# A change to a kernel

A Trainium2 kernel in Tile for eight cores. Each change is traced through the code before it is run; then its result is given, and at the end why.

## The inputs

From the reference program:

~~~python
D_MODEL = 2048
BATCH = 1
SEQ = 256
DEPTH = 2
CHUNK = 64
N_MIXERS = 2
HEAD_DIM = 64
N_HEADS = D_MODEL // HEAD_DIM
D_DECAY_LORA = max(32, int(round(1.8 * D_MODEL ** 0.5 / 32)) * 32)
D_AAA_LORA = max(32, int(round(1.8 * D_MODEL ** 0.5 / 32)) * 32)
D_GATE_LORA = max(32, int(round(0.6 * D_MODEL ** 0.8 / 32)) * 32)
D_FF = -(-8 * D_MODEL // (3 * 256)) * 256
Q_BLOCK = 128
RMS_EPS = 1e-6
GN_EPS = 64e-5
kernel_name = "rwkv7_fox_interleaved_hybrid"
_drawn_inputs = setup_float32
def setup_float32(seed: int = 0) -> dict:
    key = jax.random.key(0)
    ks = iter(jax.random.split(key, 40))
    D, H, N = D_MODEL, N_HEADS, HEAD_DIM
    nA = (DEPTH + N_MIXERS - 1) // N_MIXERS
    nB = DEPTH // N_MIXERS
    f32 = jnp.float32
    def nrm(shape, fan_in, scale=1.0):
        return scale * fan_in ** -0.5 * jax.random.normal(next(ks), shape, f32)
    def gain(shape):
        return 1.0 + 0.02 * jax.random.normal(next(ks), shape, f32)
    def unif(shape, lo, hi):
        return jax.random.uniform(next(ks), shape, f32, lo, hi)
    def small(shape, scale):
        return scale * jax.random.normal(next(ks), shape, f32)
    return {
        "x": jax.random.normal(next(ks), (BATCH, SEQ, D), f32),
        "a_norm_g": gain((nA, D)),
        "a_mix": unif((nA, 6, D), 0.0, 1.0),
        "a_w_rkv": nrm((nA, 3, D, D), D),
        "a_w0": unif((nA, D), -6.5, -1.5),
        "a_w1": nrm((nA, D, D_DECAY_LORA), D),
        "a_w2": nrm((nA, D_DECAY_LORA, D), D_DECAY_LORA, 0.5),
        "a_a0": small((nA, D), 0.1),
        "a_a1": nrm((nA, D, D_AAA_LORA), D),
        "a_a2": nrm((nA, D_AAA_LORA, D), D_AAA_LORA, 0.5),
        "a_g1": nrm((nA, D, D_GATE_LORA), D),
        "a_g2": nrm((nA, D_GATE_LORA, D), D_GATE_LORA),
        "a_k_k": 0.85 + small((nA, D), 0.05),
        "a_k_a": 1.0 + small((nA, D), 0.05),
        "a_r_k": small((nA, H, N), 0.1),
        "a_lnx_g": gain((nA, D)),
        "a_lnx_b": small((nA, D), 0.02),
        "a_w_o": nrm((nA, D, D), D),
        "b_norm_g": gain((nB, D)),
        "b_w_in": nrm((nB, D, 4 * D + 3 * H), D),
        "b_b_f": unif((nB, H), 1.0, 5.0),
        "b_qn_g": gain((nB, N)),
        "b_kn_g": gain((nB, N)),
        "b_on_g": gain((nB, D)),
        "b_w_o": nrm((nB, D, D), D),
        "f_norm_g": gain((DEPTH, D)),
        "f_w_gu": nrm((DEPTH, D, 2 * D_FF), D),
        "f_w_d": nrm((DEPTH, D_FF, D), D_FF),
        "final_g": gain((D,)),
    }
def setup_float32(seed=0):
    import zlib
    import numpy as np
    out = dict(_drawn_inputs(seed))
    spreads = {}
    factors = {'a_w1': 4.608,
     'a_w2': 4.52,
     'a_lnx_g': 4.463,
     'a_lnx_b': 2.922,
     'b_norm_g': 4.427,
     'b_qn_g': 8.0,
     'b_kn_g': 8.0,
     'b_on_g': 6.878,
     'f_norm_g': 2.859,
     'final_g': 2.737}
    for name, (base, spread) in spreads.items():
        noise = np.random.default_rng([zlib.crc32(name.encode()), seed]).standard_normal(out[name].shape)
        drawn = base * np.exp(spread * noise) if base else spread * noise
        out[name] = __import__('jax').numpy.asarray(drawn.astype(out[name].dtype))
    for name, factor in factors.items():
        out[name] = (out[name] * factor).astype(out[name].dtype)
    return out
def setup_inputs():
    return {k: jnp.asarray(v).astype(jnp.bfloat16) for k, v in setup_float32(0).items()}
~~~

## The kernel

This version passes the check below. Parts that the changes do not touch are left out, as marked.

~~~python
import math
import numpy as np
import ml_dtypes
import concourse.bass as bass
from concourse import mybir
F32 = mybir.dt.float32
F32R = mybir.dt.float32r
F16 = mybir.dt.float16
BF16 = mybir.dt.bfloat16
A = mybir.AluOpType
AF = mybir.ActivationFunctionType
AX = mybir.AxisListType
KAPPA = 0.5 * math.exp(-0.5)
EIGHT = ("core_a", "core_b", "hbm")
def input_shard_spec():
    e = EIGHT
    col = (None, e)
    return {
        "a_w_rkv": (None, None, None, e),
# ... lines 20 to 70 left out
(I_TRI, I_SH, I_E, I_BO, I_ST, I_IN, I_P16T, I_O16, I_O32, I_P16, I_NEG, I_ONE) = range(12)
def kernel(tc, ins, outs):
    nc = tc.nc
    V, S, P, T = nc.vector, nc.scalar, nc.gpsimd, nc.tensor
    out = outs[0]
    x = ins["x"]
# ... lines 77 to 83 left out
    import contextlib
    es = contextlib.ExitStack()
    cst = es.enter_context(tc.sbuf_pool(name="cst", bufs=1))
    wring = es.enter_context(tc.sbuf_pool(name="wring", bufs=12))
    ex = es.enter_context(tc.sbuf_pool(name="ex", bufs=1))
    wk = es.enter_context(tc.sbuf_pool(name="wk", bufs=2))
    psA = es.enter_context(tc.psum_pool(name="psA", bufs=4))
    psS = [es.enter_context(tc.psum_pool(name=f"psS{i}", bufs=2)) for i in range(2)]
    def pacc(shape, dt=F32):
        return psA.tile(shape, dt, name="acc")
    def psm(hf, shape, dt=F32):
        return psS[hf].tile(shape, dt, name=f"sm{hf}")
    es_x = contextlib.ExitStack()
    mixp = es_x.enter_context(tc.sbuf_pool(name="mixp", bufs=1))
    es_in = contextlib.ExitStack()
    xin = es_in.enter_context(tc.sbuf_pool(name="xin", bufs=1))
    D = nc.sync.dma_start
    xt = [xin.tile([128, 2048], BF16, name=f"xt{hf}") for hf in range(2)]
    gB = xin.tile([128, 2048], BF16, name="gB")
    cea = cst.tile([128, 3, 128], BF16, name="cea")
    mix96 = xin.tile([96, 128], BF16, name="mix96")
    lw = xin.tile([128, 16, 56], BF16, name="lw")
# ... lines 106 to 117 stand in the diff
    P.dma_start(out=w2a[0:96, 0:256], in_=ins["a_w2"][0])
    P.dma_start(out=w2a[0:96, 256:512], in_=ins["a_a2"][0])
    P.dma_start(out=w2a[96:97, 0:256], in_=ins["a_w0"][0:1, :])
    P.dma_start(out=w2a[96:97, 256:512], in_=ins["a_a0"][0:1, :])
    for i, ap in enumerate([ins["a_k_k"][0, :], ins["a_k_a"][0, :]]):
        P.dma_start(out=prm[:, i, :], in_=ap.partition_broadcast(128))
# ... lines 124 to 129 stand in the diff
            d = nc.sync.dma_start(out=dst, in_=src)
            if len(w_dmas) >= W:
# ... lines 132 to 137 stand in the diff
        view = src2d.rearrange("(k p) c -> p k c", p=128)[:, 8 * kh:8 * kh + 8, c0 if isinstance(c0, slice) else bass.ds(c0, n)]
        t_ = wload(lambda t_: [(t_[:, 0:8 * n].rearrange("p (k c) -> p k c", k=8), view)], W=W)
        return t_[:, 0:8 * n].rearrange("p (k c) -> p k c", k=8)
    cpk = cst.tile([128, 12, 128], BF16, name="cpk")
# ... lines 142 to 159 left out
    V.memset(mhalf[:], -0.5)
    V.memset(S0bd[:].bitcast(F32), 0.0)
    for hf in range(2):
# ... lines 163 to 168 stand in the diff
    def consts2():
        mv = mixT[:].rearrange("p (a k) -> p a k", a=6)
        for a0, c0, n in ((3, 0, 12), (4, 12, 12), (5, 24, 32)):
            P.tensor_tensor(lws[:, :, c0:c0 + n], lw[:, :, c0:c0 + n], mv[:, a0, :].unsqueeze(2).broadcast_to([128, 16, n]), A.mult)
    def consts3():
        P.tensor_copy(cr[:, 0:2, :], cea[:, 1:3, :])
        P.tensor_copy(cf[:, 2, :], cea[:, 0, :])
    def consts4():
        P.tensor_copy(cr[:, 2:4, :], cpk[:, I_SH:I_E + 1, :])
        P.tensor_copy(cf[:, 0, :], cpk[:, I_TRI, :])
        P.tensor_copy(cf[:, 1, :], cpk[:, I_BO, :])
        P.tensor_copy(cf[:, 3, :], cpk[:, I_ONE, :])
        P.tensor_copy(indr[:], ccol[:, 4:8])
        P.tensor_scalar(kah[:], prm[:, 1, :], 0.5, 0.0, A.mult, A.add)
    def params2():
        D(out=cpk[:].rearrange("p a b -> p (a b)"), in_=c_packed[:, :])
        D(out=g2[:], in_=ins["a_g2"][0].rearrange("(k p) c -> p k c", p=128))
    def params2b():
        for i, ap in enumerate([ins["a_r_k"][0].rearrange("h n -> (h n)"), ins["a_lnx_g"][0, :], ins["a_lnx_b"][0, :]]):
            D(out=prm[:, 2 + i, :], in_=ap.partition_broadcast(128))
        for hf in range(2):
            D(out=xres[hf][:], in_=x[0, bass.ds(pid * 16 + 128 * hf, 16), :].rearrange("t (g c) -> (t g) c", g=8))
        for i, ap in enumerate([ins["f_norm_g"][0, :], ins["b_norm_g"][0, :], ins["f_norm_g"][1, :], ins["final_g"][:]]):
            src = ap.rearrange("(g c) -> g c", g=8)
            D(out=gw[:, i, :], in_=bass.AP(tensor=src.tensor, offset=src.offset, ap=[[0, 16], [256, 8], [1, 256]]))
    def params3():
        D(out=selb[:], in_=c_sel[:, :])
        D(out=fxp[:, 0, :], in_=ins["b_qn_g"][0, :].partition_broadcast(128))
        D(out=fxp[:, 1, :], in_=ins["b_kn_g"][0, :].partition_broadcast(128))
        D(out=onb[:], in_=ins["b_on_g"][0, :].partition_broadcast(128))
        D(out=bfb[:], in_=ins["b_b_f"][0, :].partition_broadcast(128))
# ... lines 200 to 208 left out
    def rsqrt(dst, src, n):
        P.tensor_tensor(dst, src, mhalf[:, 0:n], A.pow)
# ... lines 211 to 216 left out
    hT = mixp.tile([128, 16, 258], F16, name="hT")
    xx = mixp.tile([128, 16, 256], F16, name="xx")
    stat = [dict(), dict()]
    def hview(hf, k):
        return hT[:, k, 2 + 128 * hf:130 + 128 * hf]
    def norm_sq(hf):
        junk = xin.tile([128, 2048], F16, name="junk")
        ss2 = xin.tile([128, 2], F32, name=f"ssx{hf}")
        for q in range(2):
            sl = slice(1024 * q, 1024 * q + 1024)
            S.activation(junk[:, sl], xt[hf][:, sl], AF.Square, accum_out=ss2[:, q:q + 1])
# ... lines 228 to 234 stand in the diff
        ss = wk.tile([128, 1], F32, name="ss")
        V.tensor_tensor(ss[:], ss2[:, 0:1], ss2[:, 1:2], A.add)
        V.tensor_scalar(ss[:], ss[:], 1.0 / 2048, 1e-6, A.mult, A.add)
        rs = wk.tile([128, 1], F32, name="rs")
        rsqrt(rs[:], ss[:], 1)
        dg = xin.tile([128, 128], F16, name=f"dg{hf}")
        V.tensor_scalar(dg[:], idh[:], rs[:], None, A.mult)
        stat[hf]["dg"] = dg
    def norm_T(hf):
        xg, dg = stat[hf]["xg"], stat[hf]["dg"]
        t0 = 2 + 128 * hf
        for q in range(4):
# ... lines 247 to 253 stand in the diff
            sl = slice(8 * q, 8 * q + 8)
            V.tensor_tensor(xx[:, sl, t0:t0 + 128], hT[:, sl, t0 + 1:t0 + 129], hT[:, sl, t0 + 2:t0 + 130], A.subtract)
    xm = [None] * 3
    def mix_tiles():
        for j in (1, 2, 0):
            xm[j] = [wring.tile([128, 2048], F16, name="w")[:].rearrange("p (k t) -> p k t", k=8) for _ in range(2)]
    def xmv(j, hf, k):
        return xm[j][k // 8][:, k % 8, 128 * hf:128 * hf + 128]
    def mix_add(j, hf):
        t0 = 128 * hf
        for q in range(2):
            v_ = xm[j][q][:, :, t0:t0 + 128]
            V.tensor_tensor(v_, v_, hT[:, 8 * q:8 * q + 8, t0 + 2:t0 + 130], A.add)
    def mix_k(hf):
        for k in range(16):
            V.tensor_scalar(xmv(1, hf, k), xx[:, k, 128 * hf:128 * hf + 128], mixT[:, 16 + k:17 + k], None, A.mult)
    def mix_v(k0, k1):
        for k in range(k0, k1):
            S.activation(xm[2][k // 8][:, k % 8, :], xx[:, k, :], AF.Copy, scale=mixT[:, 32 + k:33 + k])
    def mix_r(k0, k1):
# ... lines 274 to 279 stand in the diff
            T.matmul(lp[hf][:, 0:56], hview(hf, k), lw[:, k, :], start=(k == 0), stop=False)
    def lora_x(hf):
        for k in range(16):
            T.matmul(lp[hf][:, 0:56], xx[:, k, 128 * hf:128 * hf + 128], lws[:, k, :], start=False, stop=(k == 15))
    def lora_send(hf):
        cc = cc_holder["cc"]
        p = lp[hf]
        ls = wk.tile([128, 56], F16, name="ls")
        th = wk.tile([128, 32], F32, name="lth")
# ... lines 289 to 295 stand in the diff
    st = [dict(), dict()]
    acc3 = [None] * 3
    def proj(j, hf, wr, split=False):
        if acc3[j] is None:
            acc3[j] = pacc([128, 512])
        dst = acc3[j][:, 256 * hf:256 * hf + 256]
        st[hf]["rkv"[j]] = dst
# ... lines 303 to 310 stand in the diff
        d = st[hf]
        p = psm(hf, [128, 4, 256], F16)
        lc = wk.tile([128, 2, 8, 12], F16, name="lc")
        lg = wk.tile([128, 8, 32], F16, name="lgc")
        V.tensor_copy(lc[:], lab[hf][:, :, 0:24].rearrange("p r (j c) -> p j r c", j=2))
        P.tensor_copy(lg[:], lab[hf][:, :, 24:56])
        for q in range(2):
# ... lines 318 to 329 stand in the diff
        T.matmul(c[:, 0:256], cr[:, 0, :], th[:, 0:256], start=True, stop=True)
        T.matmul(c[:, 256:512], cr[:, 1, :], th[:, 0:256], start=True, stop=True)
        S.copy(lt[:, 2:4, :], p[:, 2:4, 0:128])
        e1 = sc.tile([128, 256], F32, name="e1")
        e2 = sc.tile([128, 256], F32, name="e2")
        e3 = sc.tile([128, 256], F32, name=f"e3{hf}")
        S.activation(e2[:], c[:, 0:256], AF.Exp, bias=ccol[:, 1:2], scale=KAPPA)
# ... lines 337 to 342 stand in the diff
        def sct(shape, dt, nm):
            return sc.tile(shape, dt, name=f"{nm}{hf}")
        e1, e2, e3 = d["e"]
        kp = d["k"]
        tha = f(d["th"][:, 256:512])
# ... lines 348 to 352 left out
        V.scalar_tensor_tensor(m[:], tha, -1.0, kah[:], A.add, A.mult)
        ss = wk.tile([128, 4], F32, name="ss4")
        V.tensor_reduce(ss[:], h4(sq[:]), AX.X, A.add)
# ... lines 356 to 359 left out
        V.scalar_tensor_tensor(k2[:], m[:], 1.0, kp, A.add, A.mult)
# ... lines 361 to 363 left out
        at = sp.tile([128, 256], F32, name="at")
        V.scalar_tensor_tensor(at[:], kk[:], -1.0, e1[:], A.mult, A.mult)
        V.scalar_tensor_tensor(kk[:], tha, 1.0, kk[:], A.add, A.mult)
# ... lines 367 to 372 stand in the diff
            sl = slice(128 * q, 128 * q + 128)
            T.transpose(p1[:, q, 1, :], f(kt[:, sl]), cf[:, 2, :])
        for q in range(2):
            sl = slice(128 * q, 128 * q + 128)
            T.transpose(p2[:, q, :], at[:, sl], cf[:, 2, :])
        for q in range(2):
            sl = slice(128 * q, 128 * q + 128)
            T.transpose(p1[:, q, 0, :], f(bt[:, sl]), cf[:, 2, :])
        ar = sct([128, 2, 2, 128], F32R, "ar")
        bk = sct([128, 2, 2, 128], F32R, "bk")
        d["ar"], d["bk"] = ar, bk
# ... lines 384 to 389 stand in the diff
        At, Ta, Tb, Tm, W = mt("At"), mt("Ta"), mt("Tb"), mt("Tm"), mt("W")
        Ak, Rb, Rk = mt("Ak"), mt("Rb"), mt("Rk")
        d["At"], d["Ak"], d["Rb"], d["Rk"] = At, Ak, Rb, Rk
        G = [slice(0, 2), slice(2, 4)]
        def evac(dst, src, e):
            (V.tensor_copy if e else S.copy)(dst, src)
        def outer(l, lc_, r_, rc):
            ps = [psm(hf, [128, 2, 128]) for _ in range(2)]
# ... lines 398 to 402 left out
        d["outer"], d["G"] = outer, G
        def grp(p_, e, lhs, rhs, extra=None):
            for i in (2 * e, 2 * e + 1):
                T.matmul(p_[:, i, :], lhs[:, i, :], rhs[:, i, :], start=True, stop=extra is None)
# ... lines 407 to 412 stand in the diff
        ps = outer(bk, 0, ar, 0)
        for e in range(2):
            V.tensor_tensor(Xt[:, G[e], :], ps[e][:], mask(I_P16T, 2), A.mult)
        for e in range(2):
            V.tensor_tensor(At[:, G[e], :], ps[e][:], mask(I_ST, 2), A.mult)
# ... lines 418 to 478 stand in the diff
        return 2 * (h % 2) + h // 2
    def scan_rv(hf, sc):
        d = st[hf]
        sp = sc
        def sct(shape, dt, nm):
            return sc.tile(shape, dt, name=f"{nm}{hf}")
        ar, bk, outer, G = d["ar"], d["bk"], d["outer"], d["G"]
        rp = d["r"]
        e3 = d["e"][2]
        ps = outer(bk, 1, ar, 0)
        for e in range(2):
            V.tensor_tensor(d["Ak"][:, G[e], :], ps[e][:], mask(I_ST, 2), A.mult)
        v16 = sct([128, 256], F16, "v16")
        S.copy(v16[:], d["v"])
        d["v16"] = v16
        if hf == 0:
            v32 = sct([128, 256], F32R, "v32")
            P.tensor_copy(v32[:], v16[:])
            d["v32"] = v32
        yield
        rkw = sp.tile([128, 256], F32, name="sq")
        P.tensor_tensor(rkw[:], d["k2"][:], prm[:, 2, :], A.mult)
        rt = sp.tile([128, 256], F32, name="m")
        V.tensor_tensor(rt[:], rp, e3[:], A.mult)
        V.tensor_tensor(rkw[:], rp, rkw[:], A.mult)
        bon = wk.tile([128, 4], F32, name=f"bon{hf}")
        V.tensor_reduce(bon[:], h4(rkw[:]), AX.X, A.add)
        p1 = psm(hf, [128, 2, 128])
        for q in range(2):
            T.transpose(p1[:, q, :], rt[:, 128 * q:128 * q + 128], cf[:, 2, :])
        S.copy(ar[:, :, 1, :], p1[:])
        bv = sct([128, 256], F32, "bv")
        P.tensor_tensor(h4(bv[:]), h4(v16[:]), bc(bon[:], 64), A.mult)
        P.tensor_tensor(bv[:], bv[:], prm[:, 4, :], A.add)
        d["bv"] = bv
        yield
        for dst, c in (("Rb", 0), ("Rk", 1)):
            ps = outer(bk, c, ar, 1)
            for e in range(2):
                V.tensor_tensor(d[dst][:, G[e], :], ps[e][:], mask(I_IN, 2), A.mult)
        yield
    def scan_out(hf, sc, y_hold):
        d = st[hf]
        def sct(shape, dt, nm):
            return sc.tile(shape, dt, name=f"{nm}{hf}")
        ar, v16, T5, At = d["ar"], d["v16"], d["T5"], d["At"]
        if hf == 1:
            state_in()
            yield
        pr = psm(hf, [128, 256])
        for h in range(4):
            sl = slice(64 * h, 64 * h + 64)
            if hf == 1:
                o = 64 * (h % 2)
                T.matmul(pr[:, sl], ar[:, h // 2, 0, :], S0bd[:, h // 2, o:o + 64], start=True, stop=False)
            T.matmul(pr[:, sl], d["Ak"][:, hx(h), :], v16[:, sl], start=(hf == 0), stop=True)
        R = sct([128, 256], F16, "R")
        S.copy(R[:], pr[:])
        yield
        pz = psm(hf, [128, 256])
        for h in range(4):
            sl = slice(64 * h, 64 * h + 64)
            T.matmul(pz[:, sl], T5[:, hx(h), :], R[:, sl], start=True, stop=True)
        U = sct([128, 256], F16, "U")
        S.copy(U[:], pz[:])
        yield
        pw = psm(hf, [128, 256])
        for h in range(4):
            sl = slice(64 * h, 64 * h + 64)
            T.matmul(pw[64:128, sl], At[0:64, hx(h), 64:128], U[0:64, sl], start=True, stop=True)
        Wz = sct([128, 256], F16, "Wz")
        S.copy(Wz[64:128, :], pw[64:128, :])
        yield
        pu = psm(hf, [128, 256])
        for h in range(4):
            sl = slice(64 * h, 64 * h + 64)
            T.matmul(pu[64:128, sl], T5[64:128, hx(h), 64:128], Wz[64:128, sl], start=True, stop=True)
        V.tensor_tensor(U[64:128, :], pu[64:128, :], U[64:128, :], A.add)
        yield
        py_ = psm(hf, [128, 256])
        for h in range(4):
            sl = slice(64 * h, 64 * h + 64)
            if hf == 1:
                o = 64 * (h % 2)
                T.matmul(py_[:, sl], ar[:, h // 2, 1, :], S0bd[:, h // 2, o:o + 64], start=True, stop=False)
            T.matmul(py_[:, sl], d["Rk"][:, hx(h), :], v16[:, sl], start=(hf == 0), stop=False)
            T.matmul(py_[:, sl], d["Rb"][:, hx(h), :], U[:, sl], start=False, stop=True)
        yt = sct([128, 256], F32, "k2")
        S.copy(yt[:], py_[:])
        if hf == 0:
            U32 = sct([128, 256], F32R, "U32")
            P.tensor_copy(U32[:], U[:])
            pst = psm(hf, [128, 2, 128])
            for q in range(2):
                sl = slice(128 * q, 128 * q + 128)
                T.matmul(pst[:, q, :], d["kt"][:, sl], d["v32"][:, sl], start=True, stop=False)
                T.matmul(pst[:, q, :], d["bt"][:, sl], U32[:, sl], start=False, stop=True)
            sraw = sc.tile([128, 2, 128], F32, name="sraw")
            S.copy(sraw[:], pst[:])
            d["sraw"] = sraw
        yield
        lt = lorT[hf]
        pg = psm(hf, [128, 256])
# ... lines 582 to 590 left out
        V.tensor_scalar(vs[:], mvr[:, :, 1:2].rearrange("p a b -> p (a b)"), 64e-5, None, A.add)
# ... lines 592 to 596 left out
        V.tensor_tensor(yt[:], yt[:], d["bv"][:], A.add)
# ... lines 598 to 600 left out
        yield
    def state_in():
        pf = psm(1, [128, 2, 2])
        for q in range(2):
            sl = slice(128 * q, 128 * q + 128)
            T.matmul(pf[:, q, :], st[0]["th"][:, sl], indr[:, 0:2], start=True, stop=False)
            T.matmul(pf[:, q, :], st[1]["th"][:, sl], indr[:, 2:4], start=False, stop=True)
# ... lines 608 to 613 left out
    def out_proj(hf, yh, wo):
        p = psm(hf, [128, 8, 128], F16)
        for q in range(2):
            T.transpose(p[:, q, :], yh[:, 128 * q:128 * q + 128], idh[:])
# ... lines 618 to 631 stand in the diff
        cc.remote_dma_broadcast_einops(rsb[hf][:], par[hf][:], remote_sem=s_,
                                       rearrange="R (S t) (g c) -> S (t g) R c", sizes={"c": 256})
        cc.wait_inc(s_, 16, acquire=[rsb[hf][:]])
    def combine(hf, gi, on_pe):
        r = rsb[hf]
        xn = wk.tile([128, 256], F32, name=f"xn{hf}")
        if on_pe:
            ps1 = psm(hf, [128, 512])
            for R in range(8):
                T.matmul(ps1[:, 0:256], idh[:], r[:, R, :], start=(R == 0), stop=(R == 7))
            V.tensor_tensor(xn[:], ps1[:, 0:256], xres[hf][:], A.add)
        else:
            s1 = wk.tile([128, 4, 256], F32, name="s1", bufs=1)
            V.tensor_tensor(s1[:], r[:, 0:4, :], r[:, 4:8, :], A.add)
            V.tensor_tensor(s1[:, 0:2, :], s1[:, 0:2, :], s1[:, 2:4, :], A.add)
            V.tensor_tensor(s1[:, 0, :], s1[:, 0, :], s1[:, 1, :], A.add)
            V.tensor_tensor(xn[:], s1[:, 0, :], xres[hf][:], A.add)
# ... lines 649 to 652 left out
        xg = wk.tile([128, 256], F32, name="xgc")
        P.tensor_tensor(xg[:], xn[:], gw[:, gi, :], A.mult)
        yield
        p = psm(hf, [128, 512])
        T.matmul(p[:, 0:1], cf[:, 1, :], ss[:], start=True, stop=True)
        s2 = wk.tile([128, 1], F32, name="ss2")
        V.tensor_scalar(s2[:], p[:, 0:1], 1.0 / 2048, 1e-6, A.mult, A.add)
        rs = wk.tile([128, 1], F32, name="rs")
        rsqrt(rs[:], s2[:], 1)
        yield xg, rs
    def xchg(hf, gi, on_pe=False):
        cc = cc_holder["cc"]
        for v_ in combine(hf, gi, on_pe):
            if v_ is None:
                yield
        xg, rs = v_
        hh = wk.tile([128, 256], F16, name="hh")
        V.tensor_scalar(hh[:], xg[:], rs[:], None, A.mult)
        yield
        p = psm(hf, [128, 8, 128], F16)
        for q in range(2):
            T.transpose(p[:, q, :], hh[:, 128 * q:128 * q + 128], idh[:])
        sd = wk.tile([128, 256], F16, name="sd")
        V.tensor_copy(sd[:].rearrange("p (q g t) -> p q t g", q=2, g=8), p[:, 0:2, :].rearrange("p q (t g) -> p q t g", g=8))
        s_ = nsem()
        cc.remote_dma_broadcast_einops(agb[hf][0][:], sd[:], remote_sem=s_, repeat="R p f -> S p R f")
        cc.wait_inc(s_, 16, acquire=[agb[hf][0][:]])
        yield
# ... lines 681 to 684 left out
    def ffn(hf, wg, wu, acts):
        for b in range(3):
            p = pacc([128, 2, 2, 128])
            M = 128
            for j in range(2):
# ... lines 690 to 692 left out
                for gu, w in ((0, wg), (1, wu)):
                    for k in range(16):
                        T.matmul(p[0:m, j, gu, :], w[c][k // 8][:, k % 8, o:o + m], hk(hf, k), start=(k == 0), stop=(k == 15))
                    yield
            a = wk.tile([128, 2, 128], F16, name=f"act{b}")
            t_ = wk.tile([128, 2, 128], F32, name="tht")
            groups = [(128, slice(0, 2))] if b < 2 else [(128, slice(0, 1)), (64, slice(1, 2))]
            for m, sl in groups:
                S.activation(t_[0:m, sl, :], p[0:m, sl, 0, :], AF.Tanh, scale=0.5)
                V.scalar_tensor_tensor(t_[0:m, sl, :], t_[0:m, sl, :], 1.0, p[0:m, sl, 0, :], A.add, A.mult)
                V.tensor_tensor(a[0:m, sl, :], t_[0:m, sl, :], p[0:m, sl, 1, :], A.mult)
            acts.append(a)
    def ffn_down(hf, acts, wd):
        for n in range(4):
            a = pacc([128, 512])
# ... lines 708 to 715 left out
    def fox_proj(hf, wi, wsm, fx):
        d = st[hf]
        pf = psm(hf, [128, 512])
# ... lines 719 to 721 left out
        S.copy(hc[:, 1, :, :].rearrange("p g (r t) -> p g r t", r=8), src[:, 1])
# ... lines 723 to 726 left out
        V.tensor_tensor(xf[:], pf[:, 0:4], bfb[:], A.add)
        al = wk.tile([128, 8], F32, name=f"al{hf}")
        S.activation(al[:], pf[:, 4:12], AF.Tanh, scale=0.5)
        V.tensor_scalar(al[:], al[:], 0.5, 0.5, A.mult, A.add)
# ... lines 731 to 735 left out
        ls = fx.tile([128, 4], F32, name=f"lsg{hf}")
        V.scalar_tensor_tensor(ls[:], xf[:], 0.0, ab[:], A.min, A.subtract)
        d["ls"] = ls
        kv = fx.tile([128, 512], F32R, name=f"kv{hf}")
        d["kv"] = kv
        d["vg"], d["qk"] = pacc([128, 512]), pacc([128, 512])
        for n, (j, p, c0) in enumerate(((1, d["qk"], 256), (2, d["vg"], 0), (0, d["qk"], 0), (3, d["vg"], 256))):
            for i in range(16):
                k = i // 8 + 2 * (i % 8)
                T.matmul(p[:, c0:c0 + 256], hc[:, k % 2, k // 2, :], wi[j][k // 8][:, k % 8, :], start=(i == 0), stop=(i == 15))
                if i == 7:
                    yield
            if n == 0:
                pc = psm(hf, [128, 512])
                T.matmul(pc[:, 0:4], cf[:, 0, :], ls[:], start=True, stop=(hf == 0))
                if hf == 1:
                    T.matmul(pc[:, 0:4], cf[:, 3, :], st[0]["ls"][:], start=False, stop=True)
# ... lines 753 to 764 left out
    def fox_post(hf, fx):
# ... lines 766 to 779 left out
        P.tensor_tensor(vh[:], t1[:, 256:512], f(kv[:, 256:512]), A.add)
        d["vh"] = vh
        s8 = wk.tile([128, 8], F32, name="s8")
        V.tensor_reduce(s8[:], h4(sq[:]), AX.X, A.add)
        V.tensor_scalar(s8[:], s8[:], 1.0 / 64, 1e-6, A.mult, A.add)
# ... lines 785 to 791 left out
        V.scalar_tensor_tensor(tg[:], tg[:], 1.0, onh[:], A.add, A.mult)
        qkh = fx.tile([128, 512], F16, name="qkh")
        V.tensor_tensor(h4(qkh[:]), h4(qkf[:]), bc(r8[:], 64), A.mult)
        yield
        pt = psm(hf, [128, 8, 128], F16)
        for q in range(4):
            T.transpose(pt[:, q, :], qkh[:, 128 * q:128 * q + 128], idh[:])
        qkT = fx.tile([128, 4, 128], F16, name=f"qkT{hf}")
        V.tensor_copy(qkT[:], pt[:, 0:4, :])
        d["qkT"] = qkT
        yield
    def fox_attn(hf, fx, hold):
# ... lines 804 to 808 left out
        ps_ = [psm(hf, [128, 2, nb, 128]) for _ in range(2)]
# ... lines 810 to 821 left out
        for h2 in range(2):
            p = ps_[h2]
            nm = wk.tile([128, 2], F32, name="nm")
            V.tensor_reduce(nm[:], p[:].rearrange("p a b c -> p a (b c)"), AX.X, A.max, negate=True)
# ... lines 826 to 828 left out
        yield
        pt = psm(hf, [128, 4, 2, 128], F16)
        for h in range(4):
            for kb in range(nb):
                T.transpose(pt[:, h, kb, :], pr[:, h, kb, :], idh[:])
        V.tensor_copy(pTs[:, :, 0:nb, :], pt[:, :, 0:nb, :])
        yield
        po = psm(hf, [128, 256])
        for h in range(4):
            sl = slice(64 * h, 64 * h + 64)
            for kb in range(nb):
                T.matmul(po[:, sl], pTs[:, h, kb, :], st[kb]["vh"][:, sl], start=(kb == 0), stop=(kb == nb - 1))
# ... lines 841 to 847 left out
        V.tensor_reduce(s4[:], h4(sq[:]), AX.X, A.add)
        V.tensor_scalar(s4[:], s4[:], 1.0 / 64, 1e-6, A.mult, A.add)
# ... lines 850 to 855 left out
        yield
    def final(hf, on_pe=False):
        cc = cc_holder["cc"]
        for v_ in combine(hf, 3, on_pe):
            if v_ is None:
                yield
        xg, rs = v_
        ob = wk.tile([128, 256], BF16, name="ob")
        V.tensor_scalar(ob[:], xg[:], rs[:], None, A.mult)
# ... lines 865 to 868 left out
        D(out=out[0, 128 * hf:128 * hf + 128, :].rearrange("(r t) (g c) -> (t g) r c", r=8, g=8), in_=fin)
        yield
    def weave(main, side, pts):
        n = 0
        for _ in main:
            n += 1
            for _ in range(pts.count(n)):
                next(side, None)
        for _ in side:
            pass
    def drain(g):
        for _ in g:
            pass
    def load_gu(l):
        g_, u_ = [], []
        for c0, n in ((0, 256), (256, 256), (512, 192)):
            for lst, base in ((g_, 0), (u_, 5632)):
                lst.append([wload_cols(ins["f_w_gu"][l], kh, pid * 704 + (base + c0), n) for kh in range(2)])
        return g_, u_
    def load_wd(l):
        r = []
        for i in range(6):
            m = 128 if i < 5 else 64
            r.append(wload(lambda t_: [(t_[0:m, :], ins["f_w_d"][l, 128 * i:128 * i + m, :])]))
        return r
    shared = [b[0][:] for b in agb] + [b[:] for b in rsb] + [b[:] for b in lab]
    with tc.collective(replica_groups=GROUPS, shared_outs=shared, sems=NS) as cc:
        cc_holder["cc"] = cc
        ET = mybir.EngineType
        ALL = {ET.PE, ET.Activation, ET.DVE, ET.Pool}
# ... lines 899 to 965 stand in the diff
        wring2 = es.enter_context(tc.sbuf_pool(name="wring2", bufs=13, reuse_waits="tile"))
        fx = es.enter_context(tc.sbuf_pool(name="fx", bufs=1, reuse_waits="tile"))
        gqk = fx.tile([128, 8, 64], F32, name="gqk")
# ... lines 969 to 976 left out
        for h in range(4):
            P.tensor_scalar(gqk[:, h, :], fxp[:, 0, :], 0.125, 0.0, A.mult, A.add)
            P.tensor_copy(gqk[:, 4 + h, :], fxp[:, 1, :])
        P.tensor_scalar(onh[:], onb[:], 0.5, 0.0, A.mult, A.add)
# ... lines 981 to 983 left out
        for j in range(3):
            D(out=wsm[:, :, j, :], in_=ins["b_w_in"][0, :, :].rearrange("(k p) c -> p k c", p=128)[:, :, bass.ds(pid * 4 + (8192 + 32 * j), 4)])
        wi = [None] * 4
        for j in (1, 2, 0, 3):
            wi[j] = [wload_cols(ins["b_w_in"][0], kh, pid * 256 + 2048 * j, 256) for kh in range(2)]
        ffn_down(0, acts, wd)
        acts = []
        weave(ffn(1, wg, wu, acts), xchg(0, 1), [5, 7, 8, 9])
        ffn_down(1, acts, wd)
        ring[0] = wring
        wg, wu = load_gu(1)
        ring[0] = wring2
# ... lines 996 to 1008 stand in the diff
            next(fb)
# ... lines 1010 to 1016 stand in the diff
        ffn_down(0, acts, wd)
        acts = []
# ... lines 1019 to 1022 stand in the diff
~~~

## The check

Each version is built for the chip and then run in the instruction-level simulator with its race detector on. The run must end, and the outputs must be finite and agree with the reference within bounds. A version can fail by a data race, a semaphore race, a deadlock, NaN or inf, wrong values, a read of memory that it has not written, or a refusal by the build. The simulator fills memory that was never written with NaN and refuses most reads of bytes that still belong to an earlier tile. Tile gives a tile its slot at its first write; tiles of one tag take their slots in the order in which the code first writes them, while other ready work may be reordered; a deadlock over slots is found when the kernel is built.

## Change 1, to the kernel above

~~~diff
--- before.py
+++ after.py
@@ -106,12 +106,13 @@
     w2a = cst.tile([97, 512], BF16, name="w2a")
     prm = cst.tile([128, 5, 256], BF16, name="prm")
     ccol = cst.tile([128, 8], F32, name="ccol")
+    D(out=xt[0][:, 0:1024], in_=x[0, 0:128, 0:1024])
+    S.dma_start(out=xt[0][:, 1024:2048], in_=x[0, 0:128, 1024:2048])
     for q in range(2):
-        D(out=xt[0][:, 1024 * q:1024 * q + 1024], in_=x[0, 0:128, 1024 * q:1024 * q + 1024])
-    S.dma_start(out=gB[:], in_=ins["a_norm_g"][0, :].partition_broadcast(128))
+        S.dma_start(out=gB[:, 1024 * q:1024 * q + 1024], in_=ins["a_norm_g"][0, 1024 * q:1024 * q + 1024].partition_broadcast(128))
     D(out=cea[:].rearrange("p a b -> p (a b)"), in_=c_early[:, :])
     D(out=mix96[:], in_=ins["a_mix"][0].rearrange("a (k c) -> (a k) c", c=128))
-    S.dma_start(out=xt[1][:], in_=x[0, 128:256, :])
+    D(out=xt[1][:], in_=x[0, 128:256, :])
     for nm, c0, n in (("a_w1", 0, 12), ("a_a1", 12, 12), ("a_g1", 24, 32)):
         D(out=lw[:, :, c0:c0 + n], in_=ins[nm][0].rearrange("(k p) c -> p k c", p=128))
     P.dma_start(out=ccol[:], in_=c_cols[:, :])
@@ -124,6 +125,10 @@
     pid = nc.sync.partition_id()
     w_dmas = []
     ring = [wring]
+    gate = [None]
+    def after(d, ins_):
+        tc.add_manual_dep(d.ins, ins_.ins.name, mybir.DependencyInfo(mybir.DependencyClass.Sync, mybir.DependencyReason.DATA),
+                          reason="let an exchange go first")
     def wload(parts, W=3):
         t_ = ring[0].tile([128, 2048], BF16, name="w")
         for dst, src in parts(t_):
@@ -132,6 +137,9 @@
                 tc.add_manual_dep(d.ins, w_dmas[-W].ins.name,
                                   mybir.DependencyInfo(mybir.DependencyClass.Sync, mybir.DependencyReason.DATA),
                                   reason="bound the weight loads in flight")
+            if gate[0] is not None:
+                after(d, gate[0])
+                gate[0] = None
             w_dmas.append(d)
         return t_
     def wload_cols(src2d, kh, c0, n, W=3):
@@ -163,6 +171,7 @@
         V.memset(lorT[hf][96:97, 0:2, :], 1.0)
     def consts1():
         V.tensor_copy(idh[:], cea[:, 0, :])
+    def consts1b():
         pm = pacc([128, 1024], BF16)
         T.transpose(pm[:, 0:96], mix96[:], cea[0:96, 0, 0:96])
         V.tensor_copy(mixT[:], pm[:, 0:96])
@@ -228,7 +237,9 @@
         stat[hf]["ss2"] = ss2
     def norm_g(hf):
         xg = xin.tile([128, 2048], F16, name=f"xg{hf}")
-        V.tensor_tensor(xg[:], xt[hf][:], gB[:], A.mult)
+        for q in range(2):
+            sl = slice(1024 * q, 1024 * q + 1024)
+            V.tensor_tensor(xg[:, sl], xt[hf][:, sl], gB[:, sl], A.mult)
         stat[hf]["xg"] = xg
     def norm_rs(hf):
         ss2 = stat[hf]["ss2"]
@@ -247,7 +258,7 @@
             p = pacc([128, 4, 128])
             for k in range(4):
                 T.matmul(p[:, k, :], xg[:, 512 * q + 128 * k:512 * q + 128 * k + 128], dg[:], start=True, stop=True)
-            (V.tensor_copy if q % 2 else S.copy)(hT[:, 4 * q:4 * q + 4, t0:t0 + 128], p[:])
+            (V.tensor_copy if q % 2 and hf == 0 else S.copy)(hT[:, 4 * q:4 * q + 4, t0:t0 + 128], p[:])
     def shift(hf):
         t0 = 128 * hf
         for q in range(2):
@@ -274,6 +285,7 @@
         for k in range(k0, k1):
             P.tensor_scalar(xm[0][k // 8][:, k % 8, :], xx[:, k, :], mixT[:, k:k + 1], 0.0, A.mult, A.add)
     lp = [None, None]
+    lsg = [None, None]
     def lora_h(hf):
         lp[hf] = psm(hf, [128, 512])
         for k in range(16):
@@ -289,7 +301,7 @@
         S.activation(ls[:, 0:12], p[:, 0:12], AF.Tanh)
         S.activation(th[:], p[:, 24:56], AF.Tanh, scale=0.5)
         V.tensor_copy(ls[:, 12:24], p[:, 12:24])
-        V.tensor_scalar(ls[:, 24:56], th[:], 0.5, 0.5, A.mult, A.add)
+        lsg[hf] = V.tensor_scalar(ls[:, 24:56], th[:], 0.5, 0.5, A.mult, A.add)
         s_ = nsem()
         cc.remote_dma_broadcast_einops(lab[hf][:], ls[:], remote_sem=s_, repeat="R p f -> S p R f")
         cc.wait_inc(s_, 16, acquire=[lab[hf][:]])
@@ -303,8 +315,12 @@
         if split:
             for k in range(16):
                 T.matmul(dst, hview(hf, k), wr[j][k // 8][:, k % 8, :], start=(k == 0), stop=False)
+                if k % 4 == 3:
+                    yield
         for k in range(16):
             T.matmul(dst, xmv(j, hf, k), wr[j][k // 8][:, k % 8, :], start=(k == 0 and not split), stop=(k == 15))
+            if k % 4 == 3:
+                yield
     def mask(i, n):
         return cpk[:, i:i + 1, :].broadcast_to([128, n, 128])
     def lora2(hf, sc):
@@ -318,12 +334,14 @@
             T.transpose(p[0:96, q, 0:128], lc[:, q, :, :], idh[:])
         lt = lorT[hf]
         V.tensor_copy(lt[0:96, 0:2, :], p[0:96, 0:2, 0:128])
+        yield
         z = psm(hf, [128, 512])
         T.matmul(z[:, 0:256], lt[0:97, 0, :], w2a[:, 0:256], start=True, stop=True)
         T.matmul(z[:, 256:512], lt[0:97, 1, :], w2a[:, 256:512], start=True, stop=True)
         th = sc.tile([128, 512], F32R, name=f"th{hf}")
         S.activation(th[:], z[:], AF.Tanh, scale=0.5)
         d["th"] = th
+        yield
         for q in range(2):
             T.transpose(p[:, 2 + q, 0:128], lg[:, 4 * q:4 * q + 4, :], idh[:])
         c = psm(hf, [128, 512])
@@ -337,6 +355,7 @@
         S.activation(e1[:], c[:, 256:512], AF.Exp, bias=ccol[:, 2:3], scale=-KAPPA)
         S.activation(e3[:], c[:, 0:256], AF.Exp, bias=ccol[:, 0:1], scale=-KAPPA)
         d["e"] = e1, e2, e3
+        yield
     def scan_inv(hf, sc):
         d = st[hf]
         sp = sc
@@ -367,6 +386,7 @@
         bt = sct([128, 256], F32R, "bt")
         V.scalar_tensor_tensor(bt[:], kk[:], 0.5, e2[:], A.mult, A.mult)
         d["k2"], d["kt"], d["bt"] = k2, kt, bt
+        yield
         p1 = psm(hf, [128, 2, 2, 128])
         p2 = psm(hf, [128, 2, 128])
         for q in range(2):
@@ -384,6 +404,7 @@
         S.copy(ar[:, :, 0, :], p2[:])
         S.copy(bk[:, 0], p1[:, 0])
         V.tensor_copy(bk[:, 1], p1[:, 1])
+        yield
         def mt(nm):
             return sct([128, 4, 128], F16, nm)
         X, Xt, X2, X2t = mt("X"), mt("Xt"), mt("X2"), mt("X2t")
@@ -407,6 +428,14 @@
                 if extra is not None:
                     T.matmul(p_[:, i, :], idh[:], extra[:, i, :], start=False, stop=True)
         id2 = idh[:].unsqueeze(1).broadcast_to([128, 2, 128])
+        def both(p_, lhs, rhs, extra=None):
+            grp(p_, 0, lhs, rhs, extra)
+            grp(p_, 1, lhs, rhs, extra)
+        def out2(dst, p_):
+            S.copy(dst[:, 0:2, :], p_[:, 0:2, :])
+            V.tensor_copy(dst[:, 2:4, :], p_[:, 2:4, :])
+        def new():
+            return psm(hf, [128, 4, 128])
         ps = outer(ar, 0, bk, 0)
         for e in range(2):
             V.tensor_tensor(X[:, G[e], :], ps[e][:], mask(I_P16, 2), A.mult)
@@ -418,61 +447,55 @@
         for e in range(2):
             P.tensor_tensor(Ta[:, G[e], :], Xt[:, G[e], :], id2, A.add)
         yield
-        pq, pqt = psm(hf, [128, 4, 128]), psm(hf, [128, 4, 128])
+        pq, pqt = new(), new()
+        both(pq, Xt, X)
+        both(pqt, X, Xt)
+        out2(X2, pq)
+        out2(X2t, pqt)
+        yield
+        pq, pqt = new(), new()
+        both(pq, X2t, X2)
+        both(pqt, X2, X2t)
+        out2(X, pq)
+        out2(Xt, pqt)
+        yield
+        p8, pt = new(), new()
+        E8 = X2t
+        both(pt, X2, Ta, Ta)
+        out2(Tb, pt)
+        both(p8, Xt, X)
         for e in range(2):
-            grp(pq, e, Xt, X)
-            grp(pqt, e, X, Xt)
-            S.copy(X2[:, G[e], :], pq[:, G[e], :])
-            V.tensor_copy(X2t[:, G[e], :], pqt[:, G[e], :])
-        yield
-        pq, pqt = psm(hf, [128, 4, 128]), psm(hf, [128, 4, 128])
+            V.tensor_tensor(E8[:, G[e], :], p8[:, G[e], :], id2, A.add)
+        yield
+        pt = new()
+        both(pt, X, Tb, Tb)
+        out2(Ta, pt)
+        yield
+        pt, pm_ = new(), new()
+        both(pm_, Ta, E8)
+        out2(Tm, pm_)
+        both(pt, E8, Ta)
+        out2(Tb, pt)
+        yield
+        pw_ = new()
+        both(pw_, At, Tm)
         for e in range(2):
-            grp(pq, e, X2t, X2)
-            grp(pqt, e, X2, X2t)
-            S.copy(X[:, G[e], :], pq[:, G[e], :])
-            V.tensor_copy(Xt[:, G[e], :], pqt[:, G[e], :])
-        yield
-        p8, pt = psm(hf, [128, 4, 128]), psm(hf, [128, 4, 128])
-        E8 = X2t
+            V.tensor_tensor(W[:, G[e], :], pw_[:, G[e], :], mask(I_O16, 2), A.mult)
+        yield
+        pm_, pt = new(), new()
+        both(pm_, Tb, W, Tm)
+        out2(X, pm_)
+        both(pt, W, Tb, Tb)
+        out2(Ta, pt)
+        yield
+        pw_ = new()
+        both(pw_, At, X)
         for e in range(2):
-            grp(pt, e, X2, Ta, Ta)
-            S.copy(Tb[:, G[e], :], pt[:, G[e], :])
-            grp(p8, e, Xt, X)
-            V.tensor_tensor(E8[:, G[e], :], p8[:, G[e], :], id2, A.add)
-        yield
-        pt = psm(hf, [128, 4, 128])
-        for e in range(2):
-            grp(pt, e, X, Tb, Tb)
-            evac(Ta[:, G[e], :], pt[:, G[e], :], e)
-        yield
-        pt, pm_ = psm(hf, [128, 4, 128]), psm(hf, [128, 4, 128])
-        for e in range(2):
-            grp(pm_, e, Ta, E8)
-            grp(pt, e, E8, Ta)
-            V.tensor_copy(Tm[:, G[e], :], pm_[:, G[e], :])
-            S.copy(Tb[:, G[e], :], pt[:, G[e], :])
-        yield
-        pw_ = psm(hf, [128, 4, 128])
-        for e in range(2):
-            grp(pw_, e, At, Tm)
-            V.tensor_tensor(W[:, G[e], :], pw_[:, G[e], :], mask(I_O16, 2), A.mult)
-        yield
-        pm_, pt = psm(hf, [128, 4, 128]), psm(hf, [128, 4, 128])
-        for e in range(2):
-            grp(pm_, e, Tb, W, Tm)
-            grp(pt, e, W, Tb, Tb)
-            evac(X[:, G[e], :], pm_[:, G[e], :], e)
-            S.copy(Ta[:, G[e], :], pt[:, G[e], :])
-        yield
-        pw_ = psm(hf, [128, 4, 128])
-        for e in range(2):
-            grp(pw_, e, At, X)
             V.tensor_tensor(W[:, G[e], :], pw_[:, G[e], :], mask(I_O32, 2), A.mult)
         yield
-        pt = psm(hf, [128, 4, 128])
-        for e in range(2):
-            grp(pt, e, W, Ta, Ta)
-            evac(Tb[:, G[e], :], pt[:, G[e], :], e)
+        pt = new()
+        both(pt, W, Ta, Ta)
+        out2(Tb, pt)
         d["T5"] = Tb
         yield
     def hx(h):
@@ -618,14 +641,16 @@
         yT = wk.tile([128, 2, 128], F16, name="yT")
         V.tensor_copy(yT[:], p[:, 0:2, :])
         for n in range(4):
-            a = pacc([128, 512])
+            a = psm(hf, [128, 512])
             for q in range(2):
                 T.matmul(a[:], yT[:, q, :], wo[q][:, 512 * n:512 * n + 512], start=(q == 0), stop=(q == 1))
             if n % 2:
                 V.tensor_copy(par[hf][:, 512 * n:512 * n + 512], a[:])
             else:
                 S.copy(par[hf][:, 512 * n:512 * n + 512], a[:])
+            yield
         scatter(hf)
+        yield
     def scatter(hf):
         cc = cc_holder["cc"]
         s_ = nsem()
@@ -899,67 +924,91 @@
         wr = [None] * 3
         wr[1] = [wload_cols(ins["a_w_rkv"][0, 1], kh, 0, 256, W=6) for kh in range(2)]
         wr[2] = [wload_cols(ins["a_w_rkv"][0, 2], kh, 0, 256, W=6) for kh in range(2)]
+        mix_tiles()
+        es_m = contextlib.ExitStack()
+        es_m.enter_context(tc.manual_schedule(engines=ALL))
+        V.memset(hT[:, :, 1:2], 0.0)
+        consts1()
+        consts3()
+        norm_sq(0)
+        norm_g(0)
+        norm_rs(0)
+        norm_T(0)
+        consts1b()
+        norm_sq(1)
+        norm_g(1)
+        shift(0)
+        consts2()
+        lora_h(0)
+        norm_rs(1)
+        mix_k(0)
+        norm_T(1)
+        lora_x(0)
+        lora_h(1)
+        lora_send(0)
+        gate[0] = lsg[0]
+        wr[0] = [wload_cols(ins["a_w_rkv"][0, 0], kh, 0, 256, W=6) for kh in range(2)]
         params2()
-        wr[0] = [wload_cols(ins["a_w_rkv"][0, 0], kh, 0, 256, W=6) for kh in range(2)]
         params2b()
-        mix_tiles()
-        sc = None
-        with tc.manual_schedule(engines=ALL):
-            V.memset(hT[:, :, 1:2], 0.0)
-            consts1()
-            consts3()
-            norm_sq(0)
-            norm_g(0)
-            norm_rs(0)
-            norm_sq(1)
-            norm_g(1)
-            consts2()
-            norm_T(0)
-            norm_rs(1)
-            shift(0)
-            lora_h(0)
-            mix_k(0)
-            norm_T(1)
-            lora_h(1)
-            shift(1)
-            lora_x(0)
-            lora_send(0)
-            mix_v(0, 8)
-            mix_r(0, 8)
-            proj(1, 0, wr, split=True)
-            mix_k(1)
-            lora_x(1)
-            lora_send(1)
-            mix_add(1, 1)
-            mix_v(8, 16)
-            mix_r(8, 16)
-            es_in.close()
-            sc = es_x.enter_context(tc.sbuf_pool(name="sc", bufs=1, reuse_waits="tile"))
-            proj(1, 1, wr)
-            consts4()
-            lora2(0, sc)
+        mix_v(0, 8)
+        mix_r(0, 8)
+        shift(1)
+        drain(proj(1, 0, wr, split=True))
+        lora_x(1)
+        mix_k(1)
+        lora_send(1)
+        gate[0] = lsg[1]
         wo = [wload(lambda t_, q=q: [(t_[:], ins["a_w_o"][0, 128 * q:128 * q + 128, :])]) for q in range(2)]
         params3()
+        es_in.close()
+        sc = es_x.enter_context(tc.sbuf_pool(name="sc", bufs=1, reuse_waits="tile"))
         yA, yB = [], []
-        drain(scan_inv(0, sc))
-        mix_add(2, 0)
-        proj(2, 0, wr)
-        mix_add(0, 0)
-        proj(0, 0, wr)
-        drain(scan_rv(0, sc))
-        lora2(1, sc)
-        mix_add(2, 1)
-        proj(2, 1, wr)
-        mix_add(0, 1)
-        proj(0, 1, wr)
+        def chain(*gs):
+            for g in gs:
+                for _ in g:
+                    yield
+        def mixq():
+            mix_v(8, 16)
+            yield
+            mix_r(8, 16)
+            yield
+            for hf in range(2):
+                for j in (2, 0):
+                    mix_add(j, hf)
+                    yield
+        def late(gf, *a):
+            for _ in gf(*a):
+                yield
+        def outs0():
+            yield from scan_out(0, sc, yA)
+            yield from out_proj(0, yA[0], wo)
+        def outs1():
+            yield from scan_out(1, sc, yB)
+            yield from out_proj(1, yB[0], wo)
+        streams = {
+            "A": chain(lora2(0, sc), scan_inv(0, sc)),
+            "G": chain(proj(1, 1, wr, split=True), proj(2, 0, wr), proj(0, 0, wr), proj(2, 1, wr), proj(0, 1, wr)),
+            "m": mixq(),
+            "r": scan_rv(0, sc),
+            "o": outs0(),
+            "B": chain(lora2(1, sc), scan_inv(1, sc)),
+            "q": scan_rv(1, sc),
+            "p": outs1(),
+            "x": xchg(0, 0, True),
+        }
+        def play(seq):
+            for c_ in seq.replace(" ", ""):
+                if c_ == "c":
+                    consts4()
+                else:
+                    next(streams[c_], None)
+        play("A GG A GG A c A mm GG A G G A m")
+        play("A GG m A GG A GG r A GG r A r B A mm B A G G B A GG B A GG")
+        play("o GG B o B o B o B o B o q B q o B o q B o B o B o B")
+        play("p p x p x p x p x p x p p")
         wg, wu = load_gu(0)
-        drain(scan_out(0, sc, yA))
-        out_proj(0, yA[0], wo)
-        drain(scan_inv(1, sc))
-        drain(scan_rv(1, sc))
-        drain(scan_out(1, sc, yB))
-        drain(xchg(0, 0, True))
-        out_proj(1, yB[0], wo)
+        for c_ in "ArGmoBqpx":
+            drain(streams[c_])
         acts = []
         weave(ffn(0, wg, wu, acts), xchg(1, 0), [3, 5, 7, 9])
         es_x.close()
@@ -996,13 +1045,9 @@
         weave(fox_proj(0, wi, wsm, fx), xchg(1, 1), [3, 4, 5, 6])
         wo2 = [wload(lambda t_, q=q: [(t_[:], ins["b_w_o"][0, 128 * q:128 * q + 128, :])]) for q in range(2)]
         oA, oB = [], []
-        def chain(*gs):
-            for g in gs:
-                for _ in g:
-                    yield
         weave(fox_proj(1, wi, wsm, fx), chain(fox_post(0, fx), fox_attn(0, fx, oA)), [1, 3, 4, 6, 7, 8])
         wd = load_wd(1)
-        out_proj(0, oA[0], wo2)
+        drain(out_proj(0, oA[0], wo2))
         xa = xchg(0, 2, True)
         fb = chain(fox_post(1, fx), fox_attn(1, fx, oB))
         for _ in range(3):
@@ -1010,7 +1055,7 @@
         next(xa)
         next(fb)
         drain(fb)
-        out_proj(1, oB[0], wo2)
+        drain(out_proj(1, oB[0], wo2))
         drain(xa)
         acts = []
         weave(ffn(0, wg, wu, acts), xchg(1, 2), [3, 5, 7, 9])
@@ -1019,4 +1064,5 @@
         weave(ffn(1, wg, wu, acts), final(0), [5, 7, 9])
         ffn_down(1, acts, wd)
         drain(final(1, True))
+        es_m.close()
     es.close()
~~~

### Trace

1. The diff in order.
   - Loads: `xt[0]` is split in halves over the sync and scalar queues and `gB` in halves on the scalar queue; `xt[1]` moves to `D`.
   - `gate`/`after`: a manual dependency from a weight DMA to a Vector instruction.
   - `consts1` is split; `consts1b` makes `mixT` through a `pacc` tile.
   - `norm_g` in halves; `norm_T(1)` evacuated by Scalar only.
   - `lsg` holds the last Vector write of `ls`.
   - `proj`, `lora2`, `scan_inv` and `out_proj` gain yields. `scan_inv` uses `both`/`out2`/`new` on `psm`. `out_proj` takes `psm(hf)` instead of `pacc`.
   - Main body: one `manual_schedule` to the end, a new head order for `norm`, `shift`, `lora` and `mix`, then streams played by strings. `xm`, `xx`, `wring`, `acc3` and `sc` are touched.
   - Tail: `drain(out_proj(...))`, `es_m.close()`.

2. Loads. `xt[0][:, 0:1024]` and `[1024:2048]` cover the tile, and the two `gB` halves cover columns 0 to 2047. `norm_g` reads the same halves. Complete.

3. Gate. `gate[0] = lsg[0]` is set after `lora_send(0)` assigns it, so the first `wr[0]` DMA depends on an instruction already traced. That instruction needs `lp[0]`, hence `lw`, `lws` and `hT`, all loaded by DMAs traced earlier. `lsg[1]` for `wo` is alike. No cycle arises.

4. `consts1b` is traced after `norm_T(0)` and before `consts2`, `mix_k(0)` and every other reader of `mixT`. `pm` is 1024 BF16 elements, 2 KiB, one bank. It is the fifth `acc` tile, and the first four are evacuated in `norm_T(0)`. Closed.

5. `scan_inv` steps. Each `new()` is [128, 4, 128] fp32, one 2 KiB bank, two slots per `hf`. In `both(pt, X2, Ta, Ta)` each index issues a start matmul and directly its closing `idh` matmul. The Trainium skill's PSUM page says a starting matmul clears written-bits over the whole bank but not the data; no group is open across another's start, so finished sums stay. `out2` reads one bank from Scalar and Vector; Tile serializes same-bank pairs of two engines. `E8 = X2t` is written after step two's reads of `X2t`. The values match the old per-`e` code.

6. Slots of `psS`. Does any step hold two tiles while a third is first written? `lora2` writes `p`, `z`, then `c`; `z` is read by `S.activation(th[:], z[:], ...)` before `c` is written. `out_proj` writes `p`, reads it into `yT`, then each `a` is evacuated before the next-but-one. Streams A, r, o, x use `psS[0]` and B, q, p use `psS[1]`, and apart from `lora2`'s `p` each printed step evacuates what it wrote. Closed for the printed lines.

7. Streams. G chunks: 8 for `proj(1,1)`, then 4 for each of (2,0), (0,0), (2,1), (0,1). The first string reaches G8 and m3, which is `mix_add(2, 0)`; G9 starts `proj(2,0)` after it. m4 comes before G13, and m5, m6 before G17. A has 3 + 12 printed steps; A15 sets `T5`, and `o` starts afterwards. `r` starts after A6 created `outer` and after G12 finished `v`. The order holds.

8. `wring`, 12 slots, by first write: `wr1` (2), `wr2` (2), `xm[1]` (2), `wr0` (2), `xm[2][0]`, `xm[0][0]`, `wo` (2). That is 12. `xm[2][1]`, thirteenth, is written at m1 and needs a slot to come free, first possible after G6, where `wr[1][0]` is last read. On the PE, G5 and G6 follow A3 and need nothing from m1; A4 has no PE work. `xm[0][1]` at m2 likewise waits only for G6, where `xm[1][0]` is last read too. With per-engine order no cycle closes.

9. Shared `sc` tags. `e1` and `e2` are used by A4 before B3 writes them again. `at` is held from A4 to A5 and B4 to B5 with no other writer between. Closed. `mixT` is now read by `mix_v(8, 16)` after `es_in.close()`; the line naming its pool is left out, so nothing is concluded from it.

10. The head order, taken for `xx`. `shift(hf)` writes `xx[:, sl, t0:t0 + 128]`: `shift(0)` fills columns 0 to 127, `shift(1)` fills 128 to 255. New order: `shift(0)`, `lora_h(0)`, `mix_k(0)`, `norm_T(1)`, `lora_x(0)`, `lora_h(1)`, `lora_send(0)`, then `mix_v(0, 8)`, `mix_r(0, 8)`, and only then `shift(1)`. Do the first readers stay in columns 0 to 127?
    - `shift(0)` itself reads `hT` columns 1 to 129; column 1 is the memset and 2 to 129 come from `norm_T(0)`. Fine.
    - `mix_k(0)` reads `xx[:, k, 0:128]`. Fine.
    - `lora_x(0)` reads `xx[:, k, 0:128]`. Fine.
    - `mix_v(0, 8)` issues `S.activation(xm[2][k // 8][:, k % 8, :], xx[:, k, :], AF.Copy, ...)`. For k = 0, 4 and 7 the input is all 256 columns, so 128 to 255 are included.
    - `mix_r(0, 8)` issues `P.tensor_scalar(..., xx[:, k, :], ...)`, again all 256.

11. Who wrote `xx[:, 0:8, 128:256]` before that? The tile is created by `mixp.tile([128, 16, 256], F16, name="xx")`, and only `shift` is printed as writing it. Before the change `shift(1)` stood ahead of `lora_x(0)` and `mix_v(0, 8)`. Now it follows both readers. Tile draws a read-after-write edge only from a write already traced; the later `shift(1)` becomes a write after read, so it is ordered behind these reads. Manual program order on Scalar, Vector and Pool, kept per engine, does not change that. The read therefore meets unwritten bytes on every schedule.

12. Consequence downstream. `xm[2][0][:, :, 128:256]` and `xm[0][0][:, :, 128:256]` would carry the fill, and `mix_add(2, 1)` only adds `hT`. `proj(2, 1)` and `proj(0, 1)` would take it into v and r of the second half. `mix_k(1)` and `lora_x(1)` come after `shift(1)` and are sound.

13. Remaining places. `drain(out_proj(...))` runs the generator fully; `es_m.close()` lies inside the collective. The last played strings trace `scatter(0)` at o11, before x1 reads `rsb[0]`. Nothing there is met earlier.

14. Weighing. The read in step 10 is certain and is met in the head of the kernel, before any scan. Step 9's pool question is unseen and stands later in the code. NaN would follow from the same read, but the read itself comes first. The forecast is a read of memory never written.

Verdict before the run: it reads memory that it has not written, or goes out of bounds (chance of passing: 6 in 100).

### Result

The version read memory that it had not written, or went out of bounds.

~~~text
concourse.bass_interp.WorkerFailure: Worker process crashed during simulation: 1 (exit code 1), 2 (exit code 1), 3 (exit code 1), 4 (exit code 1), 5 (exit code 1), 6 (exit code 1), 7 (exit code 1), 8 (exit code 1)
Worker 1 raised RuntimeError: Attempt to read data for sbuf tensor xx_183 (id: 45) accessed memory that's partially uninitialized
(The other workers' errors are in this exception's `raised`, and on stderr.)
~~~

## Trying a fix

Step 10 found it, with step 11: the message's `xx_183` is `xx`, and "partially uninitialized" fits its unwritten columns 128 to 255, which `mix_v(0, 8)` and `mix_r(0, 8)` read. The repair places `shift(1)` ahead of both; no other printed reader of `xx` precedes its writer.

~~~diff
--- before.py
+++ after.py
@@ -951,7 +951,7 @@
         params2()
         params2b()
+        shift(1)
         mix_v(0, 8)
         mix_r(0, 8)
-        shift(1)
         drain(proj(1, 0, wr, split=True))
         lora_x(1)
~~~

`shift(1)` needs only `hT`, which `norm_T(1)` has already written, and both full-width readers then wait for it. It runs on Vector, the two readers on Scalar and Pool, so each engine keeps its instruction order and slot order stays the same; no new cycle appears. The risk is a fault hidden behind the first: `mixT` is read after `es_in.close()` from an unprinted pool, and the interleaved streams have not run yet. Chance of passing: 70 in 100.

The patched version passed the check.

The run confirms that the unwritten columns were the fault and that no failure the check finds lay behind it; the patched version was not run on a chip. The patch cures the fault: both mixes now wait for `shift(1)`, which keeps its order on Vector and still stands later than before the change, behind `lora_x(0)` and `lora_send(0)`. "`hT`, which `norm_T(1)` has already written" is not wholly true: `shift(1)` also reads column 129, which `norm_T(0)` writes.

## Why change 1 failed

Tile by itself orders a read only behind overlapping writes traced before it; an overlapping write traced later is ordered behind the read and supplies nothing. The rule comes from the code and the message. Before the change `shift(1)` stood ahead of `lora_x(0)`, hence ahead of both mixes.

A chip would be harmed (not run): whatever those bytes hold would reach v and r of the second half through `proj(2, 1)` and `proj(0, 1)`.

The trace in hindsight. The forecast was right, and steps 10 and 11 decided it by the true cause. Step 3 is false in one detail: of `lw`, `lws` and `hT` only `lw` is loaded by DMAs, while `lws` is computed on Pool in `consts2` and `hT` is copied out of PSUM in `norm_T`. All of that is traced earlier, so its conclusion that no cycle arises stands. Recounted, the 12 `wring` tiles before `xm[2][1]` in step 8, the chunks and the 3 + 12 steps of stream A in step 7, and `scatter(0)` at the eleventh `o` in step 13 hold. Step 9's doubt about `mixT` after `es_in.close()` rested on a left-out pool line; the patched version keeps that order and passes, which settles it for the simulator only. Step 8's claim that A4 has no PE work also rests partly on left-out lines of `scan_inv`.

To carry over. When a reorder moves a call that fills one part of a tile, list every reader that now stands before it and check whether its slice reaches into that part, as `xx[:, k, :]` does here, or stays in what is already written.
